# A change to a kernel

A Trainium2 kernel in Tile for eight cores. Each change is traced through the code before it is run; then its result is given, and at the end why.

## The inputs

From the reference program:

~~~python
D_MODEL = 1024
BATCH = 1
SEQ = 512
DEPTH = 2
N_MIXERS = 2
N_HEADS = 16
A_LATENT = 128
A_VHEAD = 64
IDX_HEADS = 8
IDX_DIM = 64
TOPK_MAX = 256
Q_BLOCK = 128
B_KV_HEADS = 2
B_HEAD_DIM = 64
WINDOW = 128
D_FF = ((8 * D_MODEL + 3 * 256 - 1) // (3 * 256)) * 256
REL_BUCKETS = 32
REL_MAX_DIST = 128
EPS = 1e-6
A_SIZES = [N_HEADS * A_LATENT, A_LATENT, IDX_HEADS * IDX_DIM, IDX_DIM, IDX_HEADS]
A_IN = sum(A_SIZES)
B_SIZES = [N_HEADS * B_HEAD_DIM, B_KV_HEADS * B_HEAD_DIM, B_KV_HEADS * B_HEAD_DIM]
B_IN = sum(B_SIZES)
N_A_LAYERS = (DEPTH + 1) // 2
N_B_LAYERS = DEPTH // 2
kernel_name = "hybrid_dsa_swa_sink_t5bias_swiglu"
_drawn_inputs = setup_float32
def setup_float32(seed: int = 0) -> dict:
    key = jax.random.key(0)
    ks = jax.random.split(key, 20)
    f = jnp.float32
    def w(k, shape, fan_in):
        return jax.random.normal(k, shape, f) * (fan_in ** -0.5)
    def gain(k, shape):
        return 1.0 + 0.02 * jax.random.normal(k, shape, f)
    return {
        "x": jax.random.normal(ks[0], (BATCH, SEQ, D_MODEL), f),
        "rel_bias": 0.5 * jax.random.normal(ks[1], (REL_BUCKETS, N_HEADS), f),
        "attn_norm": gain(ks[2], (DEPTH, D_MODEL)),
        "ffn_norm": gain(ks[3], (DEPTH, D_MODEL)),
        "final_norm": gain(ks[4], (D_MODEL,)),
        "a_w_in": w(ks[5], (N_A_LAYERS, D_MODEL, A_IN), D_MODEL),
        "a_latent_norm": gain(ks[6], (N_A_LAYERS, A_LATENT)),
        "a_w_uv": w(ks[7], (N_A_LAYERS, N_HEADS, A_LATENT, A_VHEAD), A_LATENT),
        "a_w_out": w(ks[8], (N_A_LAYERS, N_HEADS * A_VHEAD, D_MODEL), N_HEADS * A_VHEAD),
        "b_w_in": w(ks[9], (N_B_LAYERS, D_MODEL, B_IN), D_MODEL),
        "b_b_in": 0.02 * jax.random.normal(ks[10], (N_B_LAYERS, B_IN), f),
        "b_sinks": 0.5 * jax.random.normal(ks[11], (N_B_LAYERS, N_HEADS), f),
        "b_w_out": w(ks[12], (N_B_LAYERS, N_HEADS * B_HEAD_DIM, D_MODEL), N_HEADS * B_HEAD_DIM),
        "b_b_out": 0.02 * jax.random.normal(ks[13], (N_B_LAYERS, D_MODEL), f),
        "ffn_w_gate_up": w(ks[14], (DEPTH, D_MODEL, 2 * D_FF), D_MODEL),
        "ffn_w_down": w(ks[15], (DEPTH, D_FF, D_MODEL), D_FF),
    }
def setup_float32(seed=0):
    import zlib
    import numpy as np
    out = dict(_drawn_inputs(seed))
    spreads = {}
    factors = {'ffn_norm': 2.842,
     'final_norm': 8.289,
     'a_latent_norm': 6.796,
     'b_b_in': 21.914,
     'b_sinks': 31.51,
     'b_b_out': 18.451}
    for name, (base, spread) in spreads.items():
        noise = np.random.default_rng([zlib.crc32(name.encode()), seed]).standard_normal(out[name].shape)
        drawn = base * np.exp(spread * noise) if base else spread * noise
        out[name] = __import__('jax').numpy.asarray(drawn.astype(out[name].dtype))
    for name, factor in factors.items():
        out[name] = (out[name] * factor).astype(out[name].dtype)
    return out
def setup_inputs():
    return {k: jnp.asarray(v).astype(jnp.bfloat16) for k, v in setup_float32(0).items()}
~~~

## The kernel

This version passes the check below. Parts that the changes do not touch are left out, as marked.

~~~python
import ml_dtypes
import numpy as np
import concourse.bass as bass
from concourse import mybir
G8 = [list(range(8))]
BF = mybir.dt.bfloat16
F32 = mybir.dt.float32
AF = mybir.ActivationFunctionType
ALU = mybir.AluOpType
AX = mybir.AxisListType
NEG = -1e30
DFF_C = 352
EPS = 1e-6
ALL = ("core_a", "core_b", "hbm")
def input_shard_spec():
    return {
        "rel_bias": (None, ALL),
        "a_w_uv": (None, ALL, None, None),
        "a_w_out": (None, ALL, None),
        "b_sinks": (None, ALL),
        "b_w_out": (None, ALL, None),
        "ffn_w_down": (None, ALL, None),
    }
def _bucket(n):
    n = np.maximum(n, 0)
    nf = np.maximum(n, 16).astype(np.float32)
    large = 16 + (np.log(nf / np.float32(16)) / np.float32(np.log(8.0)) * np.float32(16)).astype(np.int32)
    large = np.minimum(large, 31)
    return np.where(n < 16, n, large)
# ... lines 30 to 48 left out
    oh = np.zeros((33, 768), np.float32)
# ... lines 50 to 52 left out
    oh[b, x] = 1.0
# ... lines 54 to 59 left out
class Plan:
    LAT = 0.16
    def __init__(self, slots):
        self.eng = {}
        self.done = {}
        self.slots = {k: [0.0] * n for k, n in slots.items()}
        self.turn = {k: 0 for k in slots}
        self.run_list = []
    def add(self, gen, at=0.0):
        self.run_list.append([gen, None, at])
    def _start(self, rq):
# ... lines 71 to 90 left out
    def _step(self, item, token):
        try:
            item[1] = item[0].send(token)
            item[1]["at"] = item[2]
        except StopIteration:
            self.run_list.remove(item)
    def go(self):
        for it in list(self.run_list):
            self._step(it, None)
        while self.run_list:
            best = None
            for it in self.run_list:
                s = self._start(it[1])
                if s is not None and (best is None or s < best[0]):
                    best = (s, it)
            (t, _), it = best
            rq = it[1]
            end = t
            for e, d in rq["eng"].items():
                self.eng[e] = t + d
                end = max(end, t + d)
            if rq["dma"]:
                end = max(t + 0.55, self.eng.get("dma", 0.0)) + rq["dma"]
                self.eng["dma"] = end
                end += 0.3
            for tag in rq["alloc"]:
                s = self.slots[tag]
                s[self.turn[tag] % len(s)] = None
                rq["held"].append((tag, self.turn[tag] % len(s)))
                self.turn[tag] += 1
            for h in rq["free"]:
# ... lines 122 to 126 left out
            self._step(it, token)
def rq(eng, deps=(), alloc=(), held=None, free=(), sets=None, dma=0.0):
    return dict(eng=eng, deps=deps, alloc=alloc, held=[] if held is None else held, free=free, sets=sets, dma=dma)
def mm(n, cols=128):
    return n * max(0.035, 0.06 * cols / 128)
def act(cols):
    return (cols + 130) / 1200.0
def dve(cols):
    return (cols + 65) / 960.0
def kernel(tc, ins, outs):
    nc = tc.nc
    ins = {k: v[:] for k, v in ins.items()}
    pid = nc.partition_id()
    C = _consts()
    d_eyes = nc.inline_tensor(C["eyes"], name="c_eyes")
    d_sel = nc.inline_tensor(C["sel"], name="c_sel")
    d_cm = nc.inline_tensor(C["cmask"], name="c_cmask")
    d_oh = nc.inline_tensor(C["oh"], name="c_oh")
    line = nc.dram_tensor("bias_line", [2, 768], BF)
    with tc.sbuf_pool(name="w", bufs=1) as wp, tc.sbuf_pool(name="s", bufs=1) as sp, \
            tc.psum_pool(name="pbig", bufs=5) as pbig, tc.psum_pool(name="pdn", bufs=1) as pdn, \
            tc.psum_pool(name="pms", bufs=1) as pms, tc.manual_schedule():
        def big(shape, dt=F32):
            return pbig.tile(shape, dt, name="big", tag="big")
        fpool = tc.sbuf_pool(name="f", bufs=1)
        fp = fpool.__enter__()
        nc.scalar.preload_act_table_set("natural_log_exp_and_others")
        kvh = pid // 4
        xrow = fp.tile([64, 1024], BF, name="xrow")
        xv = ins["x"][0].rearrange("(b r t) d -> b r t d", b=4, r=8)
        eyes = sp.tile([128, 256], BF, name="eyes")
        nc.scalar.dma_start(out=eyes[:], in_=d_eyes[:])
        ident = eyes[:, 0:128]
        anti = eyes[:, 128:256]
        for b in range(4):
            nc.sync.dma_start(out=xrow[16 * b:16 * b + 16, :], in_=xv[b, bass.ds(pid, 1)].rearrange("o t d -> (o t) d"))
        vec = fp.tile([16, 128], BF, name="vec")
        nc.scalar.dma_start(out=vec[:], in_=ins["attn_norm"].rearrange("l (k p) -> (l k) p", p=128))
        win = ins["a_w_in"][0].rearrange("(k p) f -> p k f", p=128)
        w_cq = fp.tile([128, 8, 712], BF, name="w_cq")
        for k in range(0, 8, 2):
            e = nc.sync if k % 4 else nc.scalar
            e.dma_start(out=w_cq[:, k:k + 2], in_=win[:, k:k + 2, 2048:2760])
        rbx = fp.tile([33, 2], BF, name="rbx")
        nc.vector.memset(rbx[32:33, :], NEG)
        ones = sp.tile([128, 128], BF, name="ones")
        nc.vector.memset(ones[:], 1.0)
        epsc = sp.tile([128, 1], F32, name="epsc")
        nc.vector.memset(epsc[:], EPS)
        nc.scalar.dma_start(out=rbx[0:32, :], in_=ins["rel_bias"])
        oh = fp.tile([33, 768], BF, name="oh")
        nc.scalar.dma_start(out=oh[:], in_=d_oh[:])
        self_ = sp.tile([128, 336], F32, name="self")
        nc.scalar.dma_start(out=self_[:], in_=d_sel[:])
        latg = fp.tile([64, 128], BF, name="latg")
        nc.scalar.dma_start(out=latg[:], in_=ins["a_latent_norm"].to_broadcast([64, 128]))
        cmask = sp.tile([112, 256], F32, name="cmask")
        nc.sync.dma_start(out=cmask[:], in_=d_cm[bass.ds(pid, 1)].rearrange("o p f -> (o p) f"))
        w_q = wp.tile([128, 8, 256], BF, name="w_q")
        nc.sync.dma_start(out=w_q[:], in_=win[:, :, bass.ds(pid * 256, 256)])
        vec2 = sp.tile([35, 128], BF, name="vec2")
        w_uv = wp.tile([128, 2, 64], BF, name="w_uv")
        w_ao = wp.tile([128, 1024], BF, name="w_ao")
        w_bq = wp.tile([128, 8, 128], BF, name="w_bq")
        w_bk = wp.tile([128, 8, 2, 64], BF, name="w_bk")
        w_bv = wp.tile([128, 8, 64], BF, name="w_bv")
        sinkb = sp.tile([128, 2], BF, name="sinkb")
        w_bo = wp.tile([128, 1024], BF, name="w_bo")
        w_gu = [wp.tile([128, 8, 2, 384], BF, name=f"w_gu{l}") for l in range(2)]
        w_dn = [wp.tile([128, 3, 1024], BF, name=f"w_dn{l}") for l in range(2)]
        bwin = ins["b_w_in"][0].rearrange("(k p) f -> p k f", p=128)
        kx = sp.tile([128, 8, 64], F32, name="kx")
        kvx = sp.tile([128, 4, 128], BF, name="kvx")
        kvtx = sp.tile([128, 8, 64], BF, name="kvtx")
        hx = sp.tile([128, 8, 8, 64], BF, name="hx")
        mx = sp.tile([128, 7, 256], BF, name="mx")
        rsx = [[sp.tile([128, 8, 8, 16], BF, name=f"rsx{s}_{b}") for b in range(4)] for s in range(4)]
        agx = [[sp.tile([128, 8, 8, 16], BF, name=f"agx{s}_{b}") for b in range(4)] for s in range(3)]
        ox = sp.tile([128, 4, 1024], BF, name="ox")
        outsx = [kx[:], kvx[:], kvtx[:], hx[:], mx[:], ox[:]] + [t[:] for r in rsx for t in r] + [t[:] for r in agx for t in r]
        NS = 5 + 16 + 12 + 4
        with tc.collective(replica_groups=G8, shared_outs=outsx, sems=NS) as cc:
            slot = [0]
            def send(dst, src, acq=None, **kw):
                s = cc.sems[slot[0]]
                slot[0] += 1
                inc = cc.remote_dma_broadcast_einops(dst, src, remote_sem=s, **kw)
                cc.wait_inc(s, inc, acquire=[dst if acq is None else acq])
            qbd = fp.tile([128, 3, 2, 4, 16], F32, name="qbd")
            nc.gpsimd.memset(qbd[:], 0.0)
            selw = fp.tile([128, 3, 208], F32, name="selw")
            nc.gpsimd.memset(selw[:], 0.0)
            nc.gpsimd.memset(vec2[:], 0.0)
            for l in range(2):
                nc.gpsimd.memset(w_gu[l][:, :, :, 352:384], 0.0)
            sm0 = pms.tile([128, 512], F32, name="sm0", tag="sm")
            xps = [big([128, 4, 64], BF) for _ in range(2)]
            for k in range(8):
                nc.tensor.transpose(xps[k // 4][:, k % 4, :], xrow[:, 128 * k:128 * k + 128], ident[0:64, 0:64])
            gps = big([128, 16], BF)
            nc.tensor.transpose(gps[:], vec[:], ident[0:16, 0:16])
            gA = sp.tile([128, 16], F32, name="gA")
            nc.vector.tensor_copy(gA[:], gps[:])
            xg0 = fp.tile([128, 8, 64], F32, name="xg0")
            sq0 = fp.tile([128, 8, 64], BF, name="sq0")
            hh = fp.tile([128, 8, 64], BF, name="hh")
            hl = fp.tile([128, 8, 64], BF, name="hl")
            x0 = fp.tile([128, 8, 64], F32, name="x0")
            hv = [slice(0, 4), slice(4, 8)]
            for i in range(2):
                nc.scalar.activation(sq0[:, hv[i]], xps[i][:], AF.Square)
                nc.vector.tensor_tensor(out=xg0[:, hv[i]], in0=xps[i][:], in1=gA[:, hv[i]].unsqueeze(2).to_broadcast([128, 4, 64]), op=ALU.mult)
            for i in range(2):
                nc.scalar.copy(hh[:, hv[i]], xg0[:, hv[i]])
# ... lines 241 to 244 left out
            def rstd(out, ss, d):
                nc.scalar.activation(out, ss, AF.Ln, scale=1.0 / d, bias=epsc[0:ss.shape[0], 0:1])
                nc.scalar.activation(out, out, AF.Exp, scale=-0.5)
            rs0 = fp.tile([128, 64], F32, name="rs0")
            rstd(rs0[:], ss0, 1024)
            for i in range(2):
                nc.scalar.copy(x0[:, hv[i]], xps[i][:])
            h0 = fp.tile([128, 8, 64], BF, name="h0")
            nc.vector.tensor_tensor(out=h0[:], in0=xg0[:], in1=rs0[:].unsqueeze(1).to_broadcast([128, 8, 64]), op=ALU.mult)
            kps = pdn.tile([72, 64], F32, name="kps", tag="dn")
            qps = [big([128, 64]) for f in range(4)]
# ... lines 256 to 262 left out
            ki = fp.tile([128, 64], F32, name="ki")
            wT = fp.tile([8, 48], F32, name="wT")
# ... lines 265 to 279 left out
            wtmp = fp.tile([128, 3, 16], F32, name="wtmp")
            nc.vector.tensor_tensor(out=wtmp[:], in0=wps2, in1=self_[:, 96:112].unsqueeze(1).to_broadcast([128, 3, 16]), op=ALU.mult)
            csq = fp.tile([64, 128], F32, name="csq")
            css = fp.tile([64, 1], F32, name="css")
            nc.scalar.activation(csq[:], cps[:], AF.Square, accum_out=css[:])
            crs = fp.tile([64, 1], F32, name="crs")
            rstd(crs[:], css[:], 128)
            nc.gpsimd.tensor_copy(selw[:, :, 96:112], wtmp[:])
            kv = fp.tile([64, 128], BF, name="kv")
# ... lines 289 to 291 left out
            kvt = fp.tile([128, 64], BF, name="kvt")
# ... lines 293 to 295 left out
            lsb = fp.tile([2, 768], BF, name="lsb")
# ... lines 297 to 302 left out
            for v in range(2):
                t = sp.tile([128, 2, 256], BF, name=f"hank{v}")
                for h in range(2):
                    base = line[h:h + 1, 384 * v:384 * v + 256]
                    src = bass.AP(base.tensor, base.offset, [[1, 128], [1, 256]])
                    nc.sync.dma_start(out=t[:, h, :], in_=src)
                hank.append(t)
            rw = {}
            for g in (2, 1, 0):
# ... lines 312 to 315 left out
                r = fp.tile([128, 2, n // 2], F32, name=f"rw{g}")
                nc.scalar.activation(r[:, 0], dps[:, 0:n // 2], AF.Relu)
                nc.vector.tensor_scalar(out=r[:, 1], in0=dps[:, n // 2:n], scalar1=0.0, scalar2=None, op0=ALU.max)
                rw[g] = r
            sps = big([112, 256])
# ... lines 321 to 326 left out
            for b in range(4):
                t = sp.tile([128, 8, 16], F32, name=f"xT{b}")
                nc.gpsimd.tensor_copy(t[:], x0[:, :, 16 * b:16 * b + 16])
                xT.append(t)
            kvT = sp.tile([128, 512], BF, name="kvT")
            nc.gpsimd.tensor_copy(kvT[:].rearrange("p (b r t) -> p b r t", r=8, t=16), kvtx[:].rearrange("p r (b t) -> p b r t", b=4))
            fpool.__exit__(None, None, None)
            rpool = tc.sbuf_pool(name="r", bufs=4, reuse_waits="tile")
            rp = rpool.__enter__()
            rpool3 = tc.sbuf_pool(name="r3", bufs=3, reuse_waits="tile")
            rp3 = rpool3.__enter__()
            qB, kB, vB = {}, {}, {}
            for b in range(4):
                qB[b] = sp.tile([128, 2, 128], BF, name=f"qB{b}")
                nc.gpsimd.memset(qB[b][:], 0.0)
            sc = sp.tile([112, 256], F32, name="sc")
            nc.vector.tensor_tensor(out=sc[:], in0=sps[:], in1=cmask[:], op=ALU.add)
            P = Plan({"big": 5, "dn": 1, "sm": 1})
            P.turn["big"] = 0
            gate = [gkv]
            def topk():
                wk = [sp.tile([112, 256], F32, name=f"wk{i}") for i in range(2)]
                srt = sp.tile([112, 128], F32, name="srt")
                cur = sc
                t = 0.0
                for it in range(16):
                    t = yield rq({"DVE": 0.335}, [t])
                    gate[0] = nc.vector.max(out=srt[:, 8 * it:8 * it + 8], in_=cur[:])
                    P.done[f"T{it}"] = t
                    if it < 15:
                        t = yield rq({"DVE": 0.335}, [t])
                        nxt = wk[it % 2]
                        nc.vector.match_replace(out=nxt[:], in_to_replace=srt[:, 8 * it:8 * it + 8], in_values=cur[:], imm_value=-3e38)
                        cur = nxt
                t = yield rq({"DVE": 1.2}, [t])
                srt2 = sp.tile([48, 128], F32, name="srt2")
                nc.vector.tensor_copy(srt2[:], srt[64:112, :])
                mrg = sp.tile([48, 128], F32, name="mrg")
                nc.vector.tensor_tensor(out=mrg[:], in0=srt[0:48, :], in1=srt2[:, ::-1], op=ALU.max)
                thr = sp.tile([112, 1], F32, name="thr")
                nc.vector.memset(thr[:], 0.0)
                nc.vector.tensor_reduce(out=thr[0:48, :], in_=mrg[:], axis=AX.X, op=ALU.min)
                nc.vector.tensor_copy(thr[64:112, :], thr[0:48, :])
                msk = sp.tile([112, 256], BF, name="msk")
                nc.vector.tensor_scalar(out=msk[:], in0=sc[:], scalar1=thr[:, 0:1], scalar2=NEG, op0=ALU.is_lt, op1=ALU.mult)
                t = yield rq({"Pool": 0.1}, [t], dma=0.7, sets="mask")
                send(mx[:], msk[:], repeat="R (x t) f -> S (R t) x f", sizes={"x": 7, "t": 16})
            def gated(out, in_):
                dma = nc.sync.dma_start(out=out, in_=in_)
                tc.add_manual_dep(dma.ins, gate[0].ins.name, mybir.DependencyInfo(mybir.DependencyClass.Sync, mybir.DependencyReason.DATA), reason="pace the weight loads")
            def loads():
                def ffn_parts(l):
                    gv = ins["ffn_w_gate_up"][l].rearrange("(k p) f -> p k f", p=128)
                    for j in range(2):
                        for k in range(0, 8, 4):
                            yield w_gu[l][:, k:k + 4, j, 0:352], gv[:, k:k + 4, bass.ds(pid * 352 + j * 2816, 352)]
                    yield w_dn[l][:, 0:2], ins["ffn_w_down"][l, 0:256].rearrange("(j p) d -> p j d", p=128)
                    yield w_dn[l][0:96, 2], ins["ffn_w_down"][l, 256:352]
                yield rq({"SP": 0.1})
                gated(w_uv[:], ins["a_w_uv"][0].rearrange("h r d -> r h d"))
                gated(w_ao[:], ins["a_w_out"][0])
                smalls = [(vec2[0:16, :], ins["ffn_norm"].rearrange("l (k p) -> (l k) p", p=128)),
                          (vec2[16:24, :], ins["final_norm"].rearrange("(k p) -> k p", p=128)),
                          (vec2[24:32, :], ins["b_b_out"][0].rearrange("(k p) -> k p", p=128)),
                          (vec2[32:33, :], ins["b_b_in"][:, bass.ds(pid * 128, 128)]),
                          (vec2[33:34, 0:64], ins["b_b_in"][:, bass.ds(kvh * 64 + 1024, 64)]),
                          (vec2[33:34, 64:128], ins["b_b_in"][:, bass.ds(kvh * 64 + 1024, 64)]),
                          (vec2[34:35, 0:64], ins["b_b_in"][:, bass.ds(kvh * 64 + 1152, 64)]),
                          (sinkb[:], ins["b_sinks"].to_broadcast([128, 2]))]
                for o, i in smalls:
                    gated(o, i)
                parts = list(ffn_parts(0))
                parts += [(w_bq[:], bwin[:, :, bass.ds(pid * 128, 128)]), (w_bk[:, :, 0, :], bwin[:, :, bass.ds(kvh * 64 + 1024, 64)]),
                          (w_bv[:], bwin[:, :, bass.ds(kvh * 64 + 1152, 64)]), (w_bo[:], ins["b_w_out"][0])]
                parts += list(ffn_parts(1))
                for n, (o, i) in enumerate(parts):
                    yield rq({"SP": 0.1}, [f"T{max(0, min(n - 3, 15))}"] if n >= 3 else [])
                    gated(o, i)
                    if o is parts[7][0]:
                        nc.gpsimd.tensor_copy(w_bk[:, :, 1, :], w_bk[:, :, 0, :])
            gB = sp.tile([128, 35], F32, name="gB")
            bqs = sp.tile([128, 1], F32, name="bqs")
            def small_gains():
                h = []
                t = yield rq({"PE": 0.1}, [3.0], alloc=["big"], held=h)
                ps = big([128, 36], BF)
                nc.tensor.transpose(ps[:, 0:35], vec2[:], ident[0:35, 0:35])
                t = yield rq({"DVE": 0.25}, [t], free=[h], sets="gB")
                nc.vector.tensor_copy(gB[:], ps[:, 0:35])
                nc.vector.tensor_scalar(out=bqs[:], in0=gB[:, 32:33], scalar1=0.125, scalar2=None, op0=ALU.mult)
            def gain(i):
                return gA[:, 8 * i:8 * i + 8] if i < 2 else gB[:, 8 * i - 16:8 * i - 8]
            def scatter(stage, b, yps, t, dn):
                a = rp.tile([128, 8, 8, 16], BF, name="a2a", tag="a2a")
                av = a[:].rearrange("p s d t -> p d s t")
                yv = yps[:].rearrange("p d (s t) -> p d s t", s=8)
                t1 = yield rq({"ACT": act(512)}, [t])
                nc.scalar.copy(av[:, :, 0:4], yv[:, :, 0:4])
                t2 = yield rq({"DVE": dve(512)}, [t], free=[dn])
                nc.vector.tensor_copy(av[:, :, 4:8], yv[:, :, 4:8])
                t = yield rq({"Pool": 0.1}, [t1, t2], dma=0.73)
                send(rsx[stage][b][:], a[:], rearrange="R p S d t -> S p R d t")
                return t
            def residual(stage, b, t, gidx, bias):
                if bias:
                    yield rq({"Pool": 0.3}, ["gB"])
                    nc.gpsimd.tensor_tensor(out=xT[b][:], in0=xT[b][:], in1=gain(5).unsqueeze(2).to_broadcast([128, 8, 16]), op=ALU.add)
                h = []
                t = yield rq({"PE": mm(8)}, [t], alloc=["sm"], held=h)
                ps = pms.tile([128, 160], F32, name="racc", tag="sm")
                acc = ps[:, 0:128].rearrange("p (k t) -> p k t", k=8)
                for r in range(8):
                    nc.tensor.matmul(acc, lhsT=ident, rhs=rsx[stage][b][:, r], start=(r == 0), stop=(r == 7))
                t = yield rq({"DVE": 0.2}, [t])
                x = sp.tile([128, 8, 16], F32, name=f"x{stage}_{b}")
                nc.vector.tensor_tensor(out=x[:], in0=acc, in1=xT[b][:], op=ALU.add)
                xT[b] = x
                t1 = yield rq({"ACT": 0.2}, [t])
                sq = rp.tile([128, 8, 16], BF, name="sq", tag="sq")
                nc.scalar.activation(sq[:], x[:], AF.Square)
                t2 = yield rq({"Pool": 0.35}, [t, "gB"])
                xg = rp.tile([128, 8, 16], F32, name="xg", tag="xg")
                nc.gpsimd.tensor_tensor(out=xg[:], in0=x[:], in1=gain(gidx).unsqueeze(2).to_broadcast([128, 8, 16]), op=ALU.mult)
                t = yield rq({"PE": 8 * 0.03}, [t1])
                for k in range(8):
                    nc.tensor.matmul(ps[:, 128:144], lhsT=ones[:], rhs=sq[:, k, :], start=(k == 0), stop=(k == 7))
                t = yield rq({"ACT": 0.45}, [t], free=[h])
                rs = rp.tile([128, 16], F32, name="rs", tag="rs")
                rstd(rs[:], ps[:, 128:144], 1024)
                t = yield rq({"DVE": 0.2}, [t, t2])
                hb = rp.tile([128, 8, 16], BF, name="hb", tag="hb")
                nc.vector.tensor_tensor(out=hb[:], in0=xg[:], in1=rs[:].unsqueeze(1).to_broadcast([128, 8, 16]), op=ALU.mult)
                return hb, t
            def gather(stage, b, hb, t):
                t = yield rq({"Pool": 0.1}, [t], dma=0.73)
                send(agx[stage][b][:], hb[:], repeat="R p k t -> S p R k t")
                return t
            def softmax(lg, cols, t, cs):
                nm = rp.tile([128, 2], F32, name="nm", tag="nm")
                sm = rp.tile([128, 2], F32, name="sm_", tag="sm_")
                rc = rp.tile([128, 2], F32, name="rc", tag="rc")
                pr = [rp3.tile([128, 520], BF, name=f"pr{h}", tag=f"pr{h}") for h in range(2)]
                dg = [rp3.tile([128, 128], BF, name=f"dg{h}", tag=f"dg{h}") for h in range(2)]
                pt = [rp3.tile([128, 4, 128], BF, name=f"pt{h}", tag=f"pt{h}") for h in range(2)]
# ... lines 471 to 491 left out
            def attn_a(b):
# ... lines 493 to 497 left out
                for h in range(2):
                    for k in range(8):
                        nc.tensor.matmul(qp[:, h, :].rearrange("p (r t) -> p r t", r=8), lhsT=w_q[:, k, 128 * h:128 * h + 128],
                                         rhs=hx[:, :, k, 16 * b:16 * b + 16], start=(k == 0), stop=(k == 7))
                t = yield rq({"ACT": act(256)}, [t], free=[hq])
                qT = sp.tile([128, 2, 128], BF, name=f"qT{b}")
                nc.scalar.mul(qT[:], qp[:], 128.0 ** -0.5)
                hl_ = []
                tl = [0, 0]
                lg = []
                lo = max(0, n - 256)
                tl[0] = yield rq({"PE": mm(2, n) + mm(1, 256)}, [t, "hank"] + (["mask"] if b else []), alloc=["big", "big"], held=hl_)
                for h in range(2):
                    if h:
                        tl[1] = yield rq({"PE": mm(2, n) + mm(1, 256)}, [])
                    lg.append(big([128, 512]))
                    nc.tensor.matmul(lg[h][:, 0:n], lhsT=qT[:, h, :], rhs=kvT[:, 0:n], start=True, stop=False)
                    nc.tensor.matmul(lg[h][:, lo:n], lhsT=anti, rhs=hank[0][:, h, 256 - (n - lo):256], start=False, stop=b == 0)
# ... lines 516 to 520 left out
                oT = [rp3.tile([128, 128], BF, name=f"oT{h}", tag=f"oT{h}") for h in range(2)]
                to = [0, 0]
                for h in range(2):
                    t = yield rq({"PE": mm(nk)}, [tv[h]])
                    for j in range(nk):
                        nc.tensor.matmul(lg[h][:, 0:128], lhsT=kvx[:, j, :], rhs=pt[h][:, j], start=(j == 0), stop=(j == nk - 1))
                    to[h] = yield rq({"ACT": act(128)} if h else {"DVE": dve(128)}, [t])
                    (nc.scalar.copy if h else nc.vector.tensor_copy)(oT[h][:], lg[h][:, 0:128])
                t = yield rq({"PE": mm(2)}, to)
                for h in range(2):
                    nc.tensor.matmul(lg[0][64 * h:64 * h + 64, 256:384], lhsT=w_uv[:, h, :], rhs=oT[h][:], start=True, stop=True)
                t = yield rq({"ACT": act(128)}, [t], free=[hl_])
                ov = rp3.tile([128, 128], BF, name="ov", tag="ov")
                nc.scalar.copy(ov[:], lg[0][:, 256:384])
                dn = []
                t = yield rq({"PE": mm(8)}, [t], alloc=["dn"], held=dn)
                yps = pdn.tile([128, 8, 128], F32, name="yps", tag="dn")
                for d in range(8):
                    nc.tensor.matmul(yps[:, d, :], lhsT=w_ao[:, 128 * d:128 * d + 128], rhs=ov[:], start=True, stop=True)
                return (yield from scatter(0, b, yps, t, dn))
            def ffn(l, b, t):
                ag = agx[2 * l][b]
                hg = []
                ps = []
                tj = [0, 0]
                for f in range(3):
                    tj[0] = yield rq({"PE": mm(8)}, [t], alloc=["big", "big"] if f == 0 else [], held=hg)
                    if f == 0:
                        ps = [big([128, 3, 128]) for _ in range(2)]
                    for k in range(8):
                        nc.tensor.matmul(ps[0][:, f, :].rearrange("p (r t) -> p r t", r=8), lhsT=w_gu[l][:, k, 0, 128 * f:128 * f + 128],
                                         rhs=ag[:, :, k, :], start=(k == 0), stop=(k == 7))
                th = rp3.tile([128, 3, 128], F32, name="th", tag="th")
                t1 = yield rq({"ACT": act(384)}, [tj[0]])
                nc.scalar.activation(th[:], ps[0][:], AF.Exp, scale=-1.0)
                for f in range(3):
                    tj[1] = yield rq({"PE": mm(8)}, [])
                    for k in range(8):
                        nc.tensor.matmul(ps[1][:, f, :].rearrange("p (r t) -> p r t", r=8), lhsT=w_gu[l][:, k, 1, 128 * f:128 * f + 128],
                                         rhs=ag[:, :, k, :], start=(k == 0), stop=(k == 7))
                    if f == 0:
                        t1 = yield rq({"DVE": 0.9 + dve(384)}, [t1])
                        nc.vector.tensor_scalar(out=th[:], in0=th[:], scalar1=1e30, scalar2=1.0, op0=ALU.min, op1=ALU.add)
                        nc.vector.reciprocal(th[:], th[:])
                        sg = rp3.tile([128, 3, 128], F32, name="sg", tag="sg")
                        nc.vector.tensor_tensor(out=sg[:], in0=ps[0][:], in1=th[:], op=ALU.mult)
                t = yield rq({"DVE": dve(384)}, [t1, tj[1]], free=[hg])
                ac = rp3.tile([128, 3, 128], BF, name="ac", tag="ac")
                nc.vector.tensor_tensor(out=ac[:], in0=sg[:], in1=ps[1][:], op=ALU.mult)
                dn = []
                for dd in range(2):
                    tt = yield rq({"PE": mm(12)}, [t], alloc=[] if dd else ["dn"], held=dn)
                    if dd == 0:
                        yps = pdn.tile([128, 8, 128], F32, name="yps", tag="dn")
                    for d in range(4 * dd, 4 * dd + 4):
                        for f in range(3):
                            q = 128 if f < 2 else 96
                            nc.tensor.matmul(yps[:, d, :], lhsT=w_dn[l][0:q, f, 128 * d:128 * d + 128], rhs=ac[0:q, f, :], start=(f == 0), stop=(f == 2))
                return (yield from scatter(1 + 2 * l, b, yps, tt, dn))
            def attn_b(b, t):
                ag = agx[1][b]
                hq = []
                tq = yield rq({"PE": mm(16)}, [t, "gB"], alloc=["big"], held=hq)
                qp = big([128, 4, 128])
                for i, w in enumerate((w_bq, w_bk)):
                    for k in range(8):
                        wl = w[:, k, :] if i == 0 else w[:, k].rearrange("p a d -> p (a d)")
                        nc.tensor.matmul(qp[:, i, :].rearrange("p (r t) -> p r t", r=8), lhsT=wl, rhs=ag[:, :, k, :], start=(k == 0), stop=(k == 7))
                tv = yield rq({"PE": mm(8)}, [])
                for k in range(8):
                    nc.tensor.matmul(qp[0:64, 2, :].rearrange("p (r t) -> p r t", r=8), lhsT=w_bv[:, k, :], rhs=ag[:, :, k, :], start=(k == 0), stop=(k == 7))
                t1 = yield rq({"ACT": 0.2}, [tq])
                nc.scalar.activation(qB[b][0:64, 0, :], qp[0:64, 0, :], AF.Identity, bias=bqs[0:64, 0:1], scale=0.125)
                t2 = yield rq({"DVE": 0.4}, [tq])
                kB[b] = sp.tile([128, 128], BF, name=f"kB{b}")
                nc.vector.tensor_scalar(out=qB[b][64:128, 1, :], in0=qp[64:128, 0, :], scalar1=0.125, scalar2=bqs[64:128, 0:1], op0=ALU.mult, op1=ALU.add)
                nc.vector.tensor_scalar(out=kB[b][:], in0=qp[:, 1, :], scalar1=gB[:, 33:34], scalar2=None, op0=ALU.add)
                t3 = yield rq({"ACT": 0.2}, [tv])
                vt = rp.tile([64, 128], BF, name="vt", tag="vt")
                nc.scalar.activation(vt[:], qp[0:64, 2, :], AF.Identity, bias=gB[0:64, 34:35])
                t3 = yield rq({"PE": 0.06}, [t3])
                nc.tensor.matmul(qp[:, 3, 0:64], lhsT=vt[:], rhs=ident[0:64, 0:64], start=True, stop=True)
                t3 = yield rq({"DVE": 0.15}, [t3], free=[hq], sets=f"kv{b}")
                vB[b] = sp.tile([128, 64], BF, name=f"vB{b}")
                nc.vector.tensor_copy(vB[b][:], qp[:, 3, 0:64])
                kbs = [b] if b == 0 else [b - 1, b]
                o0 = 256 - 128 * len(kbs)
                hl_ = []
                lg = []
                tl = [0, 0]
                for h in range(2):
                    tl[h] = yield rq({"PE": mm(2 * len(kbs)) + 0.03}, [t1, t2] + ([f"kv{b - 1}"] if b else []), alloc=[] if h else ["big", "big"], held=hl_)
                    lg.append(big([128, 512]))
                    for kb in kbs:
                        c0 = 128 * (kb - b + 1)
                        nc.tensor.matmul(lg[h][:, c0:c0 + 128], lhsT=qB[b][:, h, :], rhs=kB[kb][:], start=True, stop=False)
                        nc.tensor.matmul(lg[h][:, c0:c0 + 128], lhsT=anti, rhs=hank[1][:, h, c0:c0 + 128], start=False, stop=True)
                    nc.tensor.matmul(lg[h][:, 256:257], lhsT=ident, rhs=sinkb[:, h:h + 1], start=True, stop=True)
                pt, tv = yield from softmax(lg, slice(o0, 257), tl, [128 * (kb - b + 1) for kb in kbs])
                t = yield rq({"PE": mm(2 * len(kbs))}, tv + [t3])
                for h in range(2):
                    for i, kb in enumerate(kbs):
                        nc.tensor.matmul(lg[0][64 * h:64 * h + 64, 384:512], lhsT=vB[kb][:], rhs=pt[h][:, i], start=(i == 0), stop=(i == len(kbs) - 1))
                t = yield rq({"ACT": act(128)}, [t], free=[hl_])
                ov = rp3.tile([128, 128], BF, name="ov", tag="ov")
                nc.scalar.copy(ov[:], lg[0][:, 384:512])
                dn = []
                t = yield rq({"PE": mm(8)}, [t], alloc=["dn"], held=dn)
                yps = pdn.tile([128, 8, 128], F32, name="yps", tag="dn")
# ... lines 630 to 632 left out
            def final(b, h, t):
# ... lines 634 to 638 left out
                orow = rp3.tile([16, 1024], BF, name="orow", tag="orow")
                t1 = yield rq({"ACT": act(512)}, [t])
                nc.scalar.copy(orow[:, 0:512], fps[0][:].rearrange("p k d -> p (k d)"))
                t2 = yield rq({"DVE": dve(512)}, [t], free=[hf])
                nc.vector.tensor_copy(orow[:, 512:1024], fps[1][:].rearrange("p k d -> p (k d)"))
                t = yield rq({"Pool": 0.1}, [t1, t2], dma=0.73)
                send(ox[:, b, :], orow[:], repeat="R t f -> S (R t) f")
                yield rq({"SP": 0.1}, [t])
                nc.sync.dma_start(out=outs[0][0, 128 * b:128 * b + 128, :], in_=ox[:, b, :])
            def chain(b):
                t = yield from attn_a(b)
# ... lines 650 to 671 left out
~~~

## The check

Each version is built for the chip and then run in the instruction-level simulator with its race detector on. The run must end, and the outputs must be finite and agree with the reference within bounds. A version can fail by a data race, a semaphore race, a deadlock, NaN or inf, wrong values, a read of memory that it has not written, or a refusal by the build. The simulator fills memory that was never written with NaN and refuses most reads of bytes that still belong to an earlier tile. Tile gives a tile its slot at its first write; tiles of one tag take their slots in the order in which the code first writes them, while other ready work may be reordered; a deadlock over slots is found when the kernel is built.

## Change 1, to the kernel above

~~~diff
--- before.py
+++ after.py
@@ -155,40 +155,43 @@
         xrow = fp.tile([64, 1024], BF, name="xrow")
         xv = ins["x"][0].rearrange("(b r t) d -> b r t d", b=4, r=8)
         eyes = sp.tile([128, 256], BF, name="eyes")
+        vec = fp.tile([16, 128], BF, name="vec")
+        win = ins["a_w_in"][0].rearrange("(k p) f -> p k f", p=128)
+        w_cq = fp.tile([128, 8, 712], BF, name="w_cq")
+        rbx = fp.tile([33, 2], BF, name="rbx")
+        oh = fp.tile([33, 768], BF, name="oh")
+        self_ = sp.tile([128, 336], F32, name="self")
+        latg = fp.tile([64, 128], BF, name="latg")
+        cmask = sp.tile([112, 256], F32, name="cmask")
+        w_q = wp.tile([128, 8, 256], BF, name="w_q")
+        def load_cq(e, k):
+            e.dma_start(out=w_cq[:, k:k + 2], in_=win[:, k:k + 2, 2048:2760])
         nc.scalar.dma_start(out=eyes[:], in_=d_eyes[:])
+        for b in range(4):
+            nc.sync.dma_start(out=xrow[16 * b:16 * b + 16, :], in_=xv[b, bass.ds(pid, 1)].rearrange("o t d -> (o t) d"))
+        load_cq(nc.scalar, 0)
+        nc.scalar.dma_start(out=vec[:], in_=ins["attn_norm"].rearrange("l (k p) -> (l k) p", p=128))
+        load_cq(nc.sync, 2)
+        load_cq(nc.scalar, 4)
+        load_cq(nc.sync, 6)
+        nc.sync.dma_start(out=self_[:], in_=d_sel[:])
+        nc.sync.dma_start(out=w_q[:], in_=win[:, :, bass.ds(pid * 256, 256)])
+        nc.sync.dma_start(out=cmask[:], in_=d_cm[bass.ds(pid, 1)].rearrange("o p f -> (o p) f"))
+        nc.sync.dma_start(out=latg[:], in_=ins["a_latent_norm"].to_broadcast([64, 128]))
+        nc.sync.dma_start(out=rbx[0:32, :], in_=ins["rel_bias"])
+        nc.sync.dma_start(out=oh[:], in_=d_oh[:])
         ident = eyes[:, 0:128]
         anti = eyes[:, 128:256]
-        for b in range(4):
-            nc.sync.dma_start(out=xrow[16 * b:16 * b + 16, :], in_=xv[b, bass.ds(pid, 1)].rearrange("o t d -> (o t) d"))
-        vec = fp.tile([16, 128], BF, name="vec")
-        nc.scalar.dma_start(out=vec[:], in_=ins["attn_norm"].rearrange("l (k p) -> (l k) p", p=128))
-        win = ins["a_w_in"][0].rearrange("(k p) f -> p k f", p=128)
-        w_cq = fp.tile([128, 8, 712], BF, name="w_cq")
-        for k in range(0, 8, 2):
-            e = nc.sync if k % 4 else nc.scalar
-            e.dma_start(out=w_cq[:, k:k + 2], in_=win[:, k:k + 2, 2048:2760])
-        rbx = fp.tile([33, 2], BF, name="rbx")
         nc.vector.memset(rbx[32:33, :], NEG)
         ones = sp.tile([128, 128], BF, name="ones")
         nc.vector.memset(ones[:], 1.0)
         epsc = sp.tile([128, 1], F32, name="epsc")
         nc.vector.memset(epsc[:], EPS)
-        nc.scalar.dma_start(out=rbx[0:32, :], in_=ins["rel_bias"])
-        oh = fp.tile([33, 768], BF, name="oh")
-        nc.scalar.dma_start(out=oh[:], in_=d_oh[:])
-        self_ = sp.tile([128, 336], F32, name="self")
-        nc.scalar.dma_start(out=self_[:], in_=d_sel[:])
-        latg = fp.tile([64, 128], BF, name="latg")
-        nc.scalar.dma_start(out=latg[:], in_=ins["a_latent_norm"].to_broadcast([64, 128]))
-        cmask = sp.tile([112, 256], F32, name="cmask")
-        nc.sync.dma_start(out=cmask[:], in_=d_cm[bass.ds(pid, 1)].rearrange("o p f -> (o p) f"))
-        w_q = wp.tile([128, 8, 256], BF, name="w_q")
-        nc.sync.dma_start(out=w_q[:], in_=win[:, :, bass.ds(pid * 256, 256)])
         vec2 = sp.tile([35, 128], BF, name="vec2")
         w_uv = wp.tile([128, 2, 64], BF, name="w_uv")
         w_ao = wp.tile([128, 1024], BF, name="w_ao")
         w_bq = wp.tile([128, 8, 128], BF, name="w_bq")
-        w_bk = wp.tile([128, 8, 2, 64], BF, name="w_bk")
+        w_bk = wp.tile([128, 8, 64], BF, name="w_bk")
         w_bv = wp.tile([128, 8, 64], BF, name="w_bv")
         sinkb = sp.tile([128, 2], BF, name="sinkb")
         w_bo = wp.tile([128, 1024], BF, name="w_bo")
@@ -371,20 +374,25 @@
                 nc.vector.tensor_scalar(out=msk[:], in0=sc[:], scalar1=thr[:, 0:1], scalar2=NEG, op0=ALU.is_lt, op1=ALU.mult)
                 t = yield rq({"Pool": 0.1}, [t], dma=0.7, sets="mask")
                 send(mx[:], msk[:], repeat="R (x t) f -> S (R t) x f", sizes={"x": 7, "t": 16})
-            def gated(out, in_):
+            inflight = [gkv]
+            def gated(out, in_, after=None):
                 dma = nc.sync.dma_start(out=out, in_=in_)
-                tc.add_manual_dep(dma.ins, gate[0].ins.name, mybir.DependencyInfo(mybir.DependencyClass.Sync, mybir.DependencyReason.DATA), reason="pace the weight loads")
+                g = inflight[-2] if len(inflight) > 1 else inflight[0]
+                if after is None:
+                    g = gkv
+                else:
+                    inflight.append(dma)
+                tc.add_manual_dep(dma.ins, g.ins.name, mybir.DependencyInfo(mybir.DependencyClass.Sync, mybir.DependencyReason.DATA), reason="pace the weight loads")
             def loads():
                 def ffn_parts(l):
                     gv = ins["ffn_w_gate_up"][l].rearrange("(k p) f -> p k f", p=128)
                     for j in range(2):
                         for k in range(0, 8, 4):
                             yield w_gu[l][:, k:k + 4, j, 0:352], gv[:, k:k + 4, bass.ds(pid * 352 + j * 2816, 352)]
-                    yield w_dn[l][:, 0:2], ins["ffn_w_down"][l, 0:256].rearrange("(j p) d -> p j d", p=128)
+                    yield w_dn[l][:, 0:1], ins["ffn_w_down"][l, 0:128].rearrange("(j p) d -> p j d", p=128)
+                    yield w_dn[l][:, 1:2], ins["ffn_w_down"][l, 128:256].rearrange("(j p) d -> p j d", p=128)
                     yield w_dn[l][0:96, 2], ins["ffn_w_down"][l, 256:352]
                 yield rq({"SP": 0.1})
-                gated(w_uv[:], ins["a_w_uv"][0].rearrange("h r d -> r h d"))
-                gated(w_ao[:], ins["a_w_out"][0])
                 smalls = [(vec2[0:16, :], ins["ffn_norm"].rearrange("l (k p) -> (l k) p", p=128)),
                           (vec2[16:24, :], ins["final_norm"].rearrange("(k p) -> k p", p=128)),
                           (vec2[24:32, :], ins["b_b_out"][0].rearrange("(k p) -> k p", p=128)),
@@ -392,18 +400,18 @@
                           (vec2[33:34, 0:64], ins["b_b_in"][:, bass.ds(kvh * 64 + 1024, 64)]),
                           (vec2[33:34, 64:128], ins["b_b_in"][:, bass.ds(kvh * 64 + 1024, 64)]),
                           (vec2[34:35, 0:64], ins["b_b_in"][:, bass.ds(kvh * 64 + 1152, 64)]),
-                          (sinkb[:], ins["b_sinks"].to_broadcast([128, 2]))]
+                          (sinkb[:], ins["b_sinks"].to_broadcast([128, 2])),
+                          (w_uv[:], ins["a_w_uv"][0].rearrange("h r d -> r h d")), (w_ao[:], ins["a_w_out"][0])]
                 for o, i in smalls:
                     gated(o, i)
                 parts = list(ffn_parts(0))
-                parts += [(w_bq[:], bwin[:, :, bass.ds(pid * 128, 128)]), (w_bk[:, :, 0, :], bwin[:, :, bass.ds(kvh * 64 + 1024, 64)]),
+                parts += [(w_bq[:], bwin[:, :, bass.ds(pid * 128, 128)]), (w_bk[:], bwin[:, :, bass.ds(kvh * 64 + 1024, 64)]),
                           (w_bv[:], bwin[:, :, bass.ds(kvh * 64 + 1152, 64)]), (w_bo[:], ins["b_w_out"][0])]
                 parts += list(ffn_parts(1))
+                t = 4.0
                 for n, (o, i) in enumerate(parts):
-                    yield rq({"SP": 0.1}, [f"T{max(0, min(n - 3, 15))}"] if n >= 3 else [])
-                    gated(o, i)
-                    if o is parts[7][0]:
-                        nc.gpsimd.tensor_copy(w_bk[:, :, 1, :], w_bk[:, :, 0, :])
+                    t = yield rq({"SP": 1.5}, [t])
+                    gated(o, i, 1)
             gB = sp.tile([128, 35], F32, name="gB")
             bqs = sp.tile([128, 1], F32, name="bqs")
             def small_gains():
@@ -559,9 +567,14 @@
                         nc.tensor.matmul(ps[1][:, f, :].rearrange("p (r t) -> p r t", r=8), lhsT=w_gu[l][:, k, 1, 128 * f:128 * f + 128],
                                          rhs=ag[:, :, k, :], start=(k == 0), stop=(k == 7))
                     if f == 0:
-                        t1 = yield rq({"DVE": 0.9 + dve(384)}, [t1])
-                        nc.vector.tensor_scalar(out=th[:], in0=th[:], scalar1=1e30, scalar2=1.0, op0=ALU.min, op1=ALU.add)
-                        nc.vector.reciprocal(th[:], th[:])
+                        t1 = yield rq({"DVE": 0.28}, [t1])
+                        nc.vector.tensor_scalar(out=th[:], in0=th[:], scalar1=1e18, scalar2=None, op0=ALU.min)
+                    elif f == 1:
+                        t1 = yield rq({"ACT": 2 * act(384)}, [t1])
+                        nc.scalar.activation(th[:], th[:], AF.Ln, bias=1.0)
+                        nc.scalar.activation(th[:], th[:], AF.Exp, scale=-1.0)
+                    else:
+                        t1 = yield rq({"DVE": dve(384)}, [t1])
                         sg = rp3.tile([128, 3, 128], F32, name="sg", tag="sg")
                         nc.vector.tensor_tensor(out=sg[:], in0=ps[0][:], in1=th[:], op=ALU.mult)
                 t = yield rq({"DVE": dve(384)}, [t1, tj[1]], free=[hg])
@@ -584,17 +597,17 @@
                 qp = big([128, 4, 128])
                 for i, w in enumerate((w_bq, w_bk)):
                     for k in range(8):
-                        wl = w[:, k, :] if i == 0 else w[:, k].rearrange("p a d -> p (a d)")
-                        nc.tensor.matmul(qp[:, i, :].rearrange("p (r t) -> p r t", r=8), lhsT=wl, rhs=ag[:, :, k, :], start=(k == 0), stop=(k == 7))
+                        nc.tensor.matmul(qp[0:128 - 64 * i, i, :].rearrange("p (r t) -> p r t", r=8), lhsT=w[:, k, :], rhs=ag[:, :, k, :], start=(k == 0), stop=(k == 7))
                 tv = yield rq({"PE": mm(8)}, [])
                 for k in range(8):
                     nc.tensor.matmul(qp[0:64, 2, :].rearrange("p (r t) -> p r t", r=8), lhsT=w_bv[:, k, :], rhs=ag[:, :, k, :], start=(k == 0), stop=(k == 7))
                 t1 = yield rq({"ACT": 0.2}, [tq])
                 nc.scalar.activation(qB[b][0:64, 0, :], qp[0:64, 0, :], AF.Identity, bias=bqs[0:64, 0:1], scale=0.125)
-                t2 = yield rq({"DVE": 0.4}, [tq])
+                t2 = yield rq({"DVE": 0.6}, [tq])
                 kB[b] = sp.tile([128, 128], BF, name=f"kB{b}")
                 nc.vector.tensor_scalar(out=qB[b][64:128, 1, :], in0=qp[64:128, 0, :], scalar1=0.125, scalar2=bqs[64:128, 0:1], op0=ALU.mult, op1=ALU.add)
-                nc.vector.tensor_scalar(out=kB[b][:], in0=qp[:, 1, :], scalar1=gB[:, 33:34], scalar2=None, op0=ALU.add)
+                for h in range(2):
+                    nc.vector.tensor_scalar(out=kB[b][64 * h:64 * h + 64, :], in0=qp[0:64, 1, :], scalar1=gB[0:64, 33:34], scalar2=None, op0=ALU.add)
                 t3 = yield rq({"ACT": 0.2}, [tv])
                 vt = rp.tile([64, 128], BF, name="vt", tag="vt")
                 nc.scalar.activation(vt[:], qp[0:64, 2, :], AF.Identity, bias=gB[0:64, 34:35])
~~~

### Trace

1. Contents of the diff, in order.
 a. Prologue: the tiles `vec`, `w_cq`, `rbx`, `oh`, `self_`, `latg`, `cmask`, `w_q` are declared earlier. Their loads are reordered, several move from `nc.scalar` to `nc.sync`, and `load_cq(e, k)` replaces the loop.
 b. `w_bk` shrinks from [128, 8, 2, 64] to [128, 8, 64].
 c. `gated` takes its wait from `inflight` or `gkv`, not `gate[0]`.
 d. `w_dn` slices 0 and 1 get a DMA each; `w_uv` and `w_ao` join `smalls`.
 e. `parts` loses its `T{n}` deps and the GpSimd copy into `w_bk[:, :, 1, :]`; each load is planned as an SP step of 1.5 behind the previous one, from 4.0.
 f. `ffn`: add-one plus `reciprocal` becomes a clamp at 1e18 (DVE), then Ln and Exp (ACT), and `sg` moves to trip f == 2.
 g. `attn_b`: the K matmul writes `qp[0:64, 1]`; `kB` is filled by two DVE instructions.

2. Prologue. `load_cq` is called with k = 0, 2, 4, 6, so all 8 planes of `w_cq` are written, columns 2048:2760 = 712 wide, as before. `win`, `w_cq` and `pid` exist before the first call. `xrow` gets four 16-row loads, 64 rows. `rbx` is written on rows 0:32 by DMA and on row 32 by the DVE memset. Every old load (`eyes`, `vec`, `self_`, `latg`, `cmask`, `w_q`, `oh`) has one counterpart. Does moving a load to another queue lose an order? Tile makes the semaphores from the tile accesses, and no reader relied on queue order. The `ident` slice now follows the eyes load in the text and precedes its first use.

3. Shape of `w_bk`. The load is `w_bk[:]` = [128, 8, 64] from `bwin[:, :, bass.ds(kvh * 64 + 1024, 64)]`, the same shape. The removed copy filled the second 64 columns; who still reads them? The only reader is `lhsT=w[:, k, :]`, 64 columns when i == 1. The output is `qp[0:128 - 64 * i, i, :]`: partitions 0:128 for i = 0, 0:64 for i = 1. These agree. The tile shrinks by 1024 bytes per partition.

4. PSUM of `qp`, [128, 4, 128] F32 = 2048 bytes, one bank. Column group 0 completes its 8 matmuls before group 1 starts. Group 1's `start` clears bits over the bank on quadrants 0 and 1, which the Trainium skill's PSUM page gives as the zero region; group 0's data stays and is not accumulated again. Partitions 64:128 of column group 1 are now unwritten. The old `qp[:, 1, :]` read them; the new reads are `qp[0:64, 1, :]` for both h, so none touches them.

5. `kB`. For h = 0 the output is partitions 0:64, for h = 1 it is 64:128, both from PSUM partitions 0:64 with scalar `gB[0:64, 33:34]`. Is the partition move legal? There is one PSUM tensor input and a [64, 1] scalar, with starts at 0 and 64. The kernel already moves partitions so on DVE, in `tensor_copy(srt2[:], srt[64:112, :])`. The bias comes from row 33 of `vec2`, whose columns 0:64 hold the K bias. Upper and lower halves of `kB` are therefore equal copies, as before. All 128 partitions are written before the logits matmul reads `kB[kb][:]`.

6. The chain of waits in `gated`. Start: `inflight = [gkv]`. Smalls have `after` None, so g = `gkv` and nothing is appended. Part 0: length 1, g = `gkv`; list becomes [gkv, d0]. Part 1: `inflight[-2]` = `gkv`; list [gkv, d0, d1]. Part 2: g = d0. Part 9: g = d7. Part 17: g = d15. Each wait names a DMA issued earlier on the same SP queue or `gkv`, so there is no cycle. The semaphore is produced by Tile from a Sync dependency, on completion.

7. Count of parts. `ffn_parts` now yields 4 + 2 + 1 = 7. Total 7 + 4 + 7 = 18. The old test `parts[7][0]` is gone, so the shifted index matters nowhere. `w_dn[l][:, 0:1]` is [128, 1, 1024] and its source of 128 rows rearranges to j = 1; rows 0:128, 128:256, 256:352 cover the 352 rows.

8. Emission order: the code emits in Plan time, so a matmul emitted before its load would read unwritten weights. Formerly loads followed `T0..T13`, up to about 9; now part n starts near 4.0 + 1.5n, taking the token as the end time. Can chain 0 overtake? `_start`, part of `attn_a`, `chain` and `softmax` are left out; call softmax time s, and take the omitted Q step as mm(16) = 0.96.
 - `attn_a`: 0.96, 0.32, two steps of 0.24, s, then about 1.7 to the end of the copies, then the send 1.58: near 5.0 + s. Residual about 1.8 and gather 1.58: `ffn(0)` near 8.4 + s.
 - `w_gu[0]` parts start at 4.0, 5.5, 7.0, 8.5. The j = 0 pair is early; j = 1 is read from about 9.8 + s.
 - `w_dn[0]` parts start at 10, 11.5, 13. Its first read follows `ac`, about 4.0 into the ffn: 12.4 + s. Two exponentials and transposes fill s, so above 0.6 is plain from its tiles though not printed.
 - `attn_b(0)` starts near 19.3 + s; `w_bq`, `w_bk`, `w_bv` start at 14.5, 16, 17.5, and `w_bo` at 19.
 - `ffn(1)` starts near 27.4 + 2s; `w_gu[1]` ends at 25, `w_dn[1]` at 29.5, read near 31.4 + 2s.
 The tightest margin is the last slice of `w_dn[0]`. Engine contention delays chains, not the loads, since only the late `final` step shares SP.

9. `ffn` arithmetic. th = exp(-g) is clamped to 1e18 by the one-op `tensor_scalar`, a form already used with `ALU.max`. Then Ln(th + 1): argument between 1 and about 1e18. Exp(-Ln) gives 1/(1 + e), at smallest about 1e-18, finite. The preloaded `natural_log_exp_and_others` holds both functions. The activation page lists a bias immediate as an operand, so `bias=1.0` is an encodable form. The page's exp error of up to 165 ULP is far below BF16 rounding of `ac`.

10. Order within `ffn`. Trip 0: DVE clamp after the ACT Exp. Trip 1: two in-place ACT operations, same-tile dependencies seen by Tile. Trip 2: `sg` reads `ps[0]` and th; then `ac` reads `ps[1]`. `ps[0]` and `ps[1]` are separate tiles of 1536 bytes, hence separate banks, so PE writing `ps[1]` does not meet DVE on `ps[0]`. `hg` is freed only with `ac`.

11. Slots of `th` (3 buffers). The added ACT instructions sit behind other chains' ACT work; could a fourth `th` Exp be queued before the first chain's Ln? Each ffn holds two of five `big` slots from before its Exp until `ac`, so at most two are between those points. At most two `th` are live; three slots suffice. `sg` has a shorter life still.

12. Weighing. No printed line gives a certain fault. The riskiest new access is the first read of `w_dn[0][0:96, 2]` against its later emission near 13; the serial path of attention, scatter, residual, gather and gate places that read at 12.4 + s, closed unless softmax is planned below about 0.6. The second is the partition-moving `kB` write, closed by `qp[0:64, 1]` being fully written. The forecast is a pass, with some doubt left for the omitted planner lines.

Verdict before the run: it passes the check (chance of passing: 81 in 100).

### Result

The version passed the check.

## Why change 1 passed

A near version read memory that it had not written, or went out of bounds:

~~~text
concourse.bass_interp.WorkerFailure: Worker process crashed during simulation: 1 (exit code 1), 2 (exit code 1), 3 (exit code 1), 4 (exit code 1), 5 (exit code 1), 6 (exit code 1), 7 (exit code 1), 8 (exit code 1)
Worker 1 raised RuntimeError: Attempt to read data for sbuf tensor w_bk_157 (id: 22) accessed memory that's partially uninitialized
(The other workers' errors are in this exception's `raised`, and on stderr.)
~~~

From that version to this one:

~~~diff
--- before.py
+++ after.py
@@ -192,5 +192,5 @@
         w_ao = wp.tile([128, 1024], BF, name="w_ao")
         w_bq = wp.tile([128, 8, 128], BF, name="w_bq")
-        w_bk = wp.tile([128, 8, 2, 64], BF, name="w_bk")
+        w_bk = wp.tile([128, 8, 64], BF, name="w_bk")
         w_bv = wp.tile([128, 8, 64], BF, name="w_bv")
         sinkb = sp.tile([128, 2], BF, name="sinkb")
@@ -406,5 +406,5 @@
                     gated(o, i)
                 parts = list(ffn_parts(0))
-                parts += [(w_bq[:], bwin[:, :, bass.ds(pid * 128, 128)]), (w_bk[:, :, 0, :], bwin[:, :, bass.ds(kvh * 64 + 1024, 64)]),
+                parts += [(w_bq[:], bwin[:, :, bass.ds(pid * 128, 128)]), (w_bk[:], bwin[:, :, bass.ds(kvh * 64 + 1024, 64)]),
                           (w_bv[:], bwin[:, :, bass.ds(kvh * 64 + 1152, 64)]), (w_bo[:], ins["b_w_out"][0])]
                 parts += list(ffn_parts(1))
@@ -413,6 +413,4 @@
                     t = yield rq({"SP": 1.5}, [t])
                     gated(o, i, 1)
-                t = yield rq({"Pool": 0.6}, [t + 3])
-                nc.gpsimd.tensor_copy(w_bk[:, :, 1, :], w_bk[:, :, 0, :])
             gB = sp.tile([128, 35], F32, name="gB")
             bqs = sp.tile([128, 1], F32, name="bqs")
@@ -600,6 +598,5 @@
                 for i, w in enumerate((w_bq, w_bk)):
                     for k in range(8):
-                        wl = w[:, k, :] if i == 0 else w[:, k].rearrange("p a d -> p (a d)")
-                        nc.tensor.matmul(qp[:, i, :].rearrange("p (r t) -> p r t", r=8), lhsT=wl, rhs=ag[:, :, k, :], start=(k == 0), stop=(k == 7))
+                        nc.tensor.matmul(qp[0:128 - 64 * i, i, :].rearrange("p (r t) -> p r t", r=8), lhsT=w[:, k, :], rhs=ag[:, :, k, :], start=(k == 0), stop=(k == 7))
                 tv = yield rq({"PE": mm(8)}, [])
                 for k in range(8):
@@ -607,8 +604,9 @@
                 t1 = yield rq({"ACT": 0.2}, [tq])
                 nc.scalar.activation(qB[b][0:64, 0, :], qp[0:64, 0, :], AF.Identity, bias=bqs[0:64, 0:1], scale=0.125)
-                t2 = yield rq({"DVE": 0.4}, [tq])
+                t2 = yield rq({"DVE": 0.6}, [tq])
                 kB[b] = sp.tile([128, 128], BF, name=f"kB{b}")
                 nc.vector.tensor_scalar(out=qB[b][64:128, 1, :], in0=qp[64:128, 0, :], scalar1=0.125, scalar2=bqs[64:128, 0:1], op0=ALU.mult, op1=ALU.add)
-                nc.vector.tensor_scalar(out=kB[b][:], in0=qp[:, 1, :], scalar1=gB[:, 33:34], scalar2=None, op0=ALU.add)
+                for h in range(2):
+                    nc.vector.tensor_scalar(out=kB[b][64 * h:64 * h + 64, :], in0=qp[0:64, 1, :], scalar1=gB[0:64, 33:34], scalar2=None, op0=ALU.add)
                 t3 = yield rq({"ACT": 0.2}, [tv])
                 vt = rp.tile([64, 128], BF, name="vt", tag="vt")
~~~

The easiest place to break is the second K copy of layer B. In the near version the matmul read all 128 columns of `w_bk`, through `rearrange("p a d -> p (a d)")`. The DMA filled only `w_bk[:, :, 0, :]`. The other 64 columns came from the GpSimd copy behind `yield rq({"Pool": 0.6}, [t + 3])`.

The code is emitted in planned order. Part 17 of the loads starts no earlier than 4.0 + 1.5 × 17 = 29.5 and ends no earlier than 31.0, so the copy was planned no earlier than 34.0. `attn_b(0)` is planned earlier than that, with the omitted lines estimated. Its matmul was therefore emitted before the copy, and Tile cannot make a read wait for a write that the code issues later. The message says that a read of `w_bk_157` was "partially uninitialized", which fits the unfilled half. It names no instruction, but the only other printed reader of `w_bk`, the GpSimd copy, takes just the half that the DMA had filled, so the reader is that matmul.

This version has no second half to fill. `w_bk` is [128, 8, 64], one DMA writes it whole, and K lands in `qp[0:64, 1]`. The loop `for h in range(2)` then writes both halves of `kB[b]` from those 64 partitions, just before `kB` is read. The rule, that a read must be emitted after its write, comes from the code and the message.

On a chip. No chip run of this version is shown, and a pass in the simulator leaves that open.

The trace in hindsight. The forecast was right. Steps 3 and 8 decided it together: step 3 shows that the load fills all of `w_bk`, and step 8 places that load at 16 against a read near 19.3 + s. Step 5 closes the new `kB` writes.

Step 8 is false where it says "followed `T0..T13`": the old list had 6 + 4 + 6 = 16 parts, so the last, n = 15, waited on `T12`. The forecast does not depend on this.

Step 8 estimated the left-out softmax and query projection and took the chain start as zero. The pass settles, in the simulator, its doubt over the last `w_dn[0]` slice, and that the build accepts the partition-moving `kB` write and `bias=1.0`.

To carry over. When a planner emits instructions in estimated time order and a change delays a load or a derived copy, compare the planned time of each producer with that of its first reader, over every column the reader takes.
